# A change to a kernel

A Trainium2 kernel in raw Bass. Each change is traced through the code before it is run; then its result is given, and at the end why.

## The inputs

From the reference program:

~~~python
D_MODEL = 1024
BATCH = 1
SEQ = 512
DEPTH = 2
DEC_BATCH = 8
DEC_SEQ = 16
PAST_LEN = 256
CHUNK = 64
D_CONV = 512
N_CONV_HEADS = 8
CONV_WIDTH = 3
D_POOL = 512
POOL_WINDOWS = (2, 4, 8, 16)
N_POOL_GROUPS = len(POOL_WINDOWS)
POOL_GROUP = D_POOL // N_POOL_GROUPS
POOL_STATE = max(POOL_WINDOWS) - 1
D_MIX = D_CONV + D_POOL
D_IN = 3 * D_CONV + D_POOL
D_FF = 2816
N_MEM = 256
N_XHEADS = 4
XHEAD_DIM = D_MODEL // N_XHEADS
EPS = 1e-6
kernel_name = "hybrid_conv_pool_streaming_encoder_step"
_drawn_inputs = setup_inputs
def setup_inputs(seed: int = 0) -> dict:
    key = jax.random.key(seed)
    ks = jax.random.split(key, 24)
    nrm = lambda k, shape, s: jax.random.normal(k, shape, jnp.float32) * s
    return {
        "x_prompt": nrm(ks[0], (BATCH, SEQ, D_MODEL), 1.0),
        "x_sample": nrm(ks[1], (DEC_BATCH, DEC_SEQ, D_MODEL), 1.0),
        "mem_prompt": nrm(ks[2], (BATCH, N_MEM, D_MODEL), 1.0),
        "cache_mem_k": nrm(ks[3], (DEPTH, DEC_BATCH, N_MEM, N_XHEADS, XHEAD_DIM), 1.0),
        "cache_mem_v": nrm(ks[4], (DEPTH, DEC_BATCH, N_MEM, N_XHEADS, XHEAD_DIM), 1.0),
        "state_conv": nrm(ks[5], (DEPTH, DEC_BATCH, CONV_WIDTH - 1, D_CONV), 1.0),
        "state_pool": nrm(ks[6], (DEPTH, DEC_BATCH, POOL_STATE, D_POOL), 1.0),
        "ffn_norm": 1.0 + nrm(ks[7], (DEPTH, 2, D_MODEL), 0.05),
        "ffn_w_in": nrm(ks[8], (DEPTH, 2, D_MODEL, 2 * D_FF), D_MODEL ** -0.5),
        "ffn_w_out": nrm(ks[9], (DEPTH, 2, D_FF, D_MODEL), D_FF ** -0.5),
        "mix_norm": 1.0 + nrm(ks[10], (DEPTH, D_MODEL), 0.05),
        "mix_w_in": nrm(ks[11], (DEPTH, D_MODEL, D_IN), D_MODEL ** -0.5),
        "conv_w": nrm(ks[12], (DEPTH, CONV_WIDTH, D_CONV), CONV_WIDTH ** -0.5),
        "pool_w": nrm(ks[13], (DEPTH, N_POOL_GROUPS, POOL_GROUP, POOL_GROUP), POOL_GROUP ** -0.5),
        "pool_scale": 1.0 + nrm(ks[14], (DEPTH, D_POOL), 0.05),
        "mix_w_out": nrm(ks[15], (DEPTH, D_MIX, D_MODEL), D_MIX ** -0.5),
        "xattn_norm": 1.0 + nrm(ks[16], (DEPTH, D_MODEL), 0.05),
        "mem_norm": 1.0 + nrm(ks[17], (DEPTH, D_MODEL), 0.05),
        "xattn_wq": nrm(ks[18], (DEPTH, D_MODEL, D_MODEL), D_MODEL ** -0.5),
        "xattn_wkv": nrm(ks[19], (DEPTH, D_MODEL, 2 * D_MODEL), D_MODEL ** -0.5),
        "xattn_wo": nrm(ks[20], (DEPTH, D_MODEL, D_MODEL), D_MODEL ** -0.5),
        "final_norm": 1.0 + nrm(ks[21], (D_MODEL,), 0.05),
    }
def setup_inputs(seed=0):
    import zlib
    import numpy as np
    out = dict(_drawn_inputs(seed))
    spreads = {}
    factors = {'xattn_norm': 8.0}
    for name, (base, spread) in spreads.items():
        noise = np.random.default_rng([zlib.crc32(name.encode()), seed]).standard_normal(out[name].shape)
        drawn = base * np.exp(spread * noise) if base else spread * noise
        out[name] = __import__('jax').numpy.asarray(drawn.astype(out[name].dtype))
    for name, factor in factors.items():
        out[name] = (out[name] * factor).astype(out[name].dtype)
    return out
~~~

## The kernel

This version passes the check below. Parts that the changes do not touch are left out, as marked.

~~~python
import concourse.bass as bass
from concourse import mybir
from contextlib import ExitStack
D = 1024
P = 128
DEPTH = 2
TP, NB, TD = 512, 8, 16
T = TP + NB * TD
HT = T // 2
DC = 512
DFF = 2816
NMEM = 256
NH = 4
CW = 3
PS = 15
EPS = 1e-6
KC = D // P
# ... lines 18 to 21 left out
G_FFN, G_NEXT, G_MIX, G_ATT, G_MEM, G_PSCALE, G_CONV = (0, 8), 16, 24, 32, 40, 48, 52
# ... lines 23 to 39 left out
N_PRO = 8
# ... lines 41 to 49 left out
GROW_IN = dict(item_ready=4, item_done=4, w_hi=4, w_ready=4, raw_full0=16, raw_full1=16, gate_silu=2,
               hid_f32=2, hid_hi=2, hid_ready=2)
GROW_OUT = dict(item_ready=4, item_done=4, w_hi=4, w_ready=4, raw_full0=16, raw_full1=16)
GROW_BLOCKS = dict(w_ready=4, raw_full0=16, raw_full1=16)
GROW_PAIR = dict(k_turned=4, k_copied=4, scores_done=4, q_placed=1, nmax_dec=1, dec_exp=1, p_scaled=1, p_turned=1, p_placed=1,
                 raw_used=2, o_copied=1, o_turned=1, o_hi=1, o_placed=1, raw_full0=32, raw_full1=32, a_step=1,
                 v_step=5)
GROW_LAYER = dict(item_ready=N_LAYER, item_done=N_LAYER, w_hi=192, w_ready=192, raw_full0=56 * 16,
                  raw_full1=56 * 16, gate_silu=44, hid_f32=52, hid_hi=60, hid_ready=60, xn_hi=32, x_sq=32,
                  xn_ready=32, sq_added=28, recip_done=4, rstd_ready=4, par_ready=1, misc_loaded=48, pw_hi=1,
# ... lines 60 to 64 left out
class Counts:
    def __init__(self, eng, sems, settled, settles=False):
        self.settled = settled
        self.eng, self.sems, self.n, self.turns, self.last, self.settles = eng, sems, {}, [], None, settles
# ... lines 69 to 74 left out
    def take(self, name, n=1):
        self.n[name] = self.n.get(name, 0) + n
        self.eng.wait_ge(self.sems[name], self.value(name))
        if self.settles:
            self.settle()
    def settle(self):
        self.eng.sem_inc(self.settled, 1)
    def note(self, name, n=1):
        self.n[name] = self.n.get(name, 0) + n
    def did(self, name):
        self.note(name)
        self.last = name
    def own(self):
        if self.last:
            self.eng.wait_ge(self.sems[self.last], self.value(self.last))
    def loop(self, lo, hi, grow):
        return Turns(self, lo, hi, grow)
class Turns:
    def __init__(self, counts, lo, hi, grow):
        self.c, self.lo, self.hi, self.grow = counts, lo, hi, grow
    def __enter__(self):
        self.c.own()
        self.c.last = None
# ... lines 98 to 107 left out
    def __exit__(self, *error):
        if error[0]:
            return False
        self.c.own()
        self.c.last = None
# ... lines 113 to 118 left out
def program(nc, x_prompt, x_sample, mem_prompt, cache_k, cache_v, state_conv, state_pool, ffn_norm,
# ... lines 120 to 126 left out
    with ctx:
        def sb(name, shape, dt=f32):
            return ctx.enter_context(nc.sbuf_tensor(name, shape, dt))
        xT = sb("xT", [P, KC, T])
# ... lines 131 to 137 left out
        Mf = sb("Mf", [P, 7040])
# ... lines 139 to 143 left out
        ident = sb("ident", [P, P])
# ... lines 145 to 147 left out
        invc = sb("invc", [P, 16])
        small = sb("small", [P, 48])
        mem_rows = memT[:, :, :].rearrange("p k m -> p (k m)").rearrange("p (c d) -> p c d", c=2)
        gain_row = Mf[:, 5 * D:6 * D]
        psum = ctx.enter_context(nc.psum_tensor("psum", [P, 4096], f32))
        tmp = [Mf[:, i * T:(i + 1) * T] for i in range(4)]
        gate, val, sq = tmp[0:2], tmp[2:4], tmp[0:2]
        PX = PS + TP + NB * (PS + 16)
        UX = 2 + TP + NB * 18
        p_ext = [Mf[:, 2580 + i * 776:2580 + i * 776 + PX] for i in range(2)]
        u_ext = [Mf[:, 4132 + i * UX:4132 + (i + 1) * UX] for i in range(2)]
        sums = [Mf[:, 0:PX], Mf[:, 4132:4132 + PX]]
        pfx_pool = Mf[:, 5448:5928].rearrange("p (g b t) -> p g b t", g=4, t=PS)
        pfx_conv = Mf[:, 5928:5992].rearrange("p (g b t) -> p g b t", g=4, t=2)
        kv_st = [Mf[:, 2560 + i * 512:2560 + (i + 1) * 512].rearrange("p (c f) -> p c f", c=2) for i in range(4)]
        prob = [Mf[:, 4608 + i * 1024:4608 + (i + 1) * 1024].rearrange("p (t m) -> p t m", t=4) for i in range(2)]
        qblk, pblk = Mf[:, 0:2176], Mf[:, 2176:4352]
        k_dec = [Mf[:, 4352 + i * 1024:4352 + (i + 1) * 1024] for i in range(2)]
        p_dec, o_dec = Mf[:, 6400:6656], Mf[:, 6656:6912]
        KTp = Xflat[:, 0:4096].rearrange("p (a k m) -> p a k m", a=2, k=KC)
        memx = Xflat[:, 4096:8192].rearrange("p (a k m) -> p a k m", a=2, k=KC)
# ... lines 169 to 175 stand in the diff
            raw_used o_copied o_turned o_hi o_placed a_step v_step gain_loaded ms_made ms_read y_turned y_made y_sent""".split()
        S = {n: ctx.enter_context(nc.semaphore(n)) for n in names}
        def slot_of(n):
            return (n + N_PRO + (SHIFT if n >= I_ATT + A_WO else 0)) % 4
        def bank(s, b, lo=0, hi=512):
            return psum[:, (2 * s + b) * 512 + lo:(2 * s + b) * 512 + hi]
        def slot(s):
            return psum[:, s * 1024:(s + 1) * 1024]
        def tok(s):
            return slot(s).rearrange("p (b t) -> p b t", b=2)[:, :, 0:HT]
        def two(ap):
            return ap.rearrange("p (b t) -> p b t", b=2)
        def samples(ap, off, n):
            return ap[:, off:off + NB * n].rearrange("p (b t) -> p b t", b=NB)
        def diag(blk, c):
            return blk[:, c * 1024:c * 1024 + 1152].rearrange("p (e s) -> p e s", s=144)[:, :, 0:16]
        def raw_half(h):
            return raw[:, (h // 2) % 2, :].rearrange("p (k n) -> p k n", n=256)[:, :, (h % 2) * P:(h % 2 + 1) * P]
        def w_half(a, h):
            return W[:, a, h % 4, :].rearrange("p (k n) -> p k n", n=P)
        def done_value(l, n):
            return l * N_LAYER + (N_PRO + n + 1)
        def hidden(a, q):
            return H[:, a, q, :] if isinstance(q, int) else H[:, a, ds(q, 1), :].rearrange("p a t -> p (a t)")
        def dec_cols(a, c, n):
            return (a[:, :, TP + n * 32:TP + (n + 1) * 32] if isinstance(n, int) else a[:, :, ds(n * 32 + TP, 32)])\
                .rearrange("p (h c) (b t) -> p c b h t", c=2, b=2)[:, c]
        block = ctx.enter_context(nc.Block())
# ... lines 204 to 213 stand in the diff
                c.note(f"raw_full{u}", 16)
            def freed():
                c.take("w_ready", 2)
            def w_in(l, w, col):
                return ffn_w_in[ds(l, 1), w, :, ds(col, 256)]
            load(0, w_in(0, 0, 0))
            load(1, w_in(0, 0, DFF))
            def ffn_loads(l, w):
                for g, (k, g0) in enumerate(zip(GROUPS, GSTART)):
                    with c.loop(1 if w == 0 and g == 0 else 0, k // 2, GROW_BLOCKS) as i:
                        for u in range(2):
                            freed()
                            load(u, w_in(l, w, i * 256 + (g0 * P + u * DFF)))
                    with c.loop(0, 2, GROW_BLOCKS) as i:
                        for u in range(2):
                            freed()
# ... lines 230 to 235 left out
            def cached(cache, l, b, u):
                sp.dma_start(raw[:, u, :].rearrange("p (c d) -> p c d", c=2),
                             cache[ds(l, 1), ds(b, 1), :, :, :].rearrange("a b (c p) h d -> p (a b c) (h d)", p=P))\
                    .then_inc(S[f"raw_full{u}"], 16)
                c.note(f"raw_full{u}", 16)
# ... lines 241 to 262 left out
                        c.take("raw_used")
                        cached(cache_k, l, n * 2 + (4 + u), u)
                for u in range(2):
                    c.take("k_turned", 2)
                    cached(cache_v, l, 4 + u, u)
                for u in range(2):
                    c.take("raw_used")
                    cached(cache_v, l, 6 + u, u)
                for u in range(2):
                    c.take("raw_used")
                    load(u, wo[ds(l, 1), :, (2 + u) * 256:(3 + u) * 256])
                ffn_loads(l, 1)
                for u in range(2):
                    freed()
                    load(u, w_in(1 - l, 0, u * DFF))
        @block.gpsimd
# ... lines 279 to 290 stand in the diff
                    return (b % 4 + 1) * (rows + 16)
                pool.wait_ge(S["item_done"], done_value(l, n))
                c.settle()
                for b in range(NB):
                    pool.dma_start(s_out[ds(l, 1), b, :, col:col + 256].rearrange("a t f -> (a t) f"),
                                   stage[end(b) - rows:end(b), b // 4, :]).then_inc(S["stage_sent"], 16)
                pool.dma_start(p_out[ds(l, 1), :, :, col:col + 256].rearrange("a b t f -> (a b t) f"),
                               stage[16 - rows:16, 2, :]).then_inc(S["stage_sent"], 16)
                c.take("stage_sent", 16 * (NB + 1))
                pool.sem_inc(S["stage_free"], 1)
            with c.loop(0, DEPTH, GROW_LAYER) as l:
                for j in range(2):
                    sent(l, I_MIX + M_SP[j], pool_s_out, pool_p_out, j * 256, PS)
                for j in range(2):
                    sent(l, I_MIX + M_SC[j], conv_s_out, conv_p_out, j * 256, 2)
                pool.wait_ge(S["hid_ready"], l * GROW_LAYER["hid_ready"] + HID_Q)
                c.settle()
                nc.gpsimd.memset(qblk, 0.0).then_inc(S["dec_zeroed"], 1)
                for items, out, i0 in ((A_KB, mem_k_out, 0), (A_VB, mem_v_out, 2)):
                    for h in range(NH):
                        pool.wait_ge(S["item_done"], done_value(l, I_ATT + items[h]))
                        c.settle()
                        pool.dma_start(out[ds(l, 1), 0, :, h, :].rearrange("a (c p) d -> p (a c) d", p=P),
                                       kv_st[i0 + h % 2]).then_inc(S["kv_sent"], 16)
                        c.take("kv_sent", 16)
                        pool.sem_inc(S["k_sent"], 1)
                nc.gpsimd.memset(pblk, 0.0).then_inc(S["dec_zeroed"], 1)
            pool.wait_ge(S["item_done"], done_value(DEPTH - 1, I_FFN[1]))
            pool.dma_start(gain_row, final_norm.partition_broadcast(P)).then_inc(S["gain_loaded"], 16)
        @block.scalar
        def _(act):
            c = Counts(act, S, S["settled_act"])
            def split(h):
                if h % 2 == 0:
                    c.take(f"raw_full{(h // 2) % 2}", 16)
# ... lines 326 to 340 stand in the diff
                c.take("recip_done")
                c.own()
                nc.scalar.activation(rstd[:, :], sqsum[:, :], ACT.Sqrt).then_inc(S["rstd_ready"], 1)
                c.did("rstd_ready")
            def hidden_hi(out, v):
                c.take("hid_f32")
                c.own()
                nc.scalar.activation(out, v, ACT.Copy).then_inc(S["hid_hi"], 1)
# ... lines 349 to 354 stand in the diff
                nc.scalar.activation(Mf[:, 5 * D:6 * D], mem_rows[:, i, :], ACT.Square,
                                     accum_out=small[:, i:i + 1]).then_inc(S["mem_sq"], 1)
                c.did("mem_sq")
            act.wait_ge(S["mem_ms"], 1)
            c.own()
# ... lines 360 to 373 stand in the diff
                    if first and e == 0:
                        rms()
                    c.take("item_done")
                    c.own()
                    nc.scalar.activation(gate[e], gate[e], ACT.Silu).then_inc(S["gate_silu"], 1)
                    c.did("gate_silu")
                    split(h0 + 4 + e)
                for e in range(2):
                    c.take("item_ready")
                    c.note("item_done")
                    hidden_hi(hidden(0, q(e)), val[e])
                    split(h0 + 6 + e)
            def update(m, h, gcol=None):
                c.take("item_ready")
                c.take("item_done")
                if gcol is not None:
                    norm_part(m, gcol)
                split(h + 4)
# ... lines 392 to 409 left out
            with c.loop(0, DEPTH, GROW_LAYER) as l:
                c.own()
                act.dma_start(mrow[:, 0, :].rearrange("p (g d) -> p g d", g=4),
                              pool_w[ds(l, 1)].rearrange("a g c d -> c (a g) d")).then_inc(S["misc_loaded"], 16)
                act.dma_start(mrow[0:NB * PS, 1, :], state_pool[ds(l, 1)].rearrange("a b t f -> (a b t) f"))\
                    .then_inc(S["misc_loaded"], 16)
                act.dma_start(mrow[0:NB * 2, 2, :], state_conv[ds(l, 1)].rearrange("a b t f -> (a b t) f"))\
                    .then_inc(S["misc_loaded"], 16)
                c.take("par_ready")
                ffn(0)
                c.take("misc_loaded", 48)
                c.own()
                nc.scalar.activation(pw[:, 0, :, :], mrow[:, 0, :].rearrange("p (g f) -> p g f", g=4), ACT.Copy)\
                    .then_inc(S["pw_hi"], 1)
                c.did("pw_hi")
                c.take("item_ready")
                c.note("item_done")
                h = H_MIX
                for kind, e in MIX_STEPS:
# ... lines 429 to 432 left out
                    if kind == "W":
                        c.own()
                        nc.scalar.activation(two(H[:, 0, 4 + e, :]), tok(slot_of(n)), ACT.Copy,
                                             scale=parl[:, G_PSCALE + e:G_PSCALE + e + 1]).then_inc(S["part_hi"], 1)
                        c.did("part_hi")
                    c.note("item_done")
# ... lines 439 to 442 left out
                    if kind in "PCVB":
                        split(h + 4)
# ... lines 445 to 447 left out
                for m in range(KC):
# ... lines 449 to 452 left out
                    c.own()
                    nc.scalar.activation(H[:, 0, m, :], val[m % 2], ACT.Copy).then_inc(S["hid_hi"], 1)
                    c.did("hid_hi")
                    split(H_Q + 4 + m)
                for k in range(KC):
                    c.own()
                    nc.scalar.activation(memx[:, 0, k, :], memT[:, k, :], ACT.Copy,
                                         scale=parl[:, G_MEM + k:G_MEM + k + 1]).then_inc(S["part_hi"], 1)
                    c.did("part_hi")
                def part_hi(out, in_):
                    c.own()
                    nc.scalar.activation(out, in_, ACT.Copy).then_inc(S["part_hi"], 1)
                    c.did("part_hi")
                h = H_KV
                for kind, e in ATT_STEPS:
                    if kind == "s":
                        continue
# ... lines 470 to 474 left out
                    if kind == "V":
                        part_hi(Vp[0][:, :, e * 256:(e + 1) * 256], two(slot(s))[:, :, 0:256])
                    if kind == "S":
                        c.take("nmax_ready")
                        for t in range(4):
                            c.own()
                            last = "exp_done" if t == 3 else "a_step"
                            o = 4 + 16 * (e % 2)
                            nc.scalar.activation(prob[e % 2][:, t, :], slot(s)[:, t * 256:(t + 1) * 256], ACT.Exp,
                                                 bias=small[:, o + t:o + t + 1], scale=1.0 / 16,
                                                 accum_out=small[:, o + 4 + t:o + 5 + t]).then_inc(S[last], 1)
                            c.did(last)
                    if kind == "T":
                        part_hi(PT[:, 0, :, :], two(slot(s)))
                    if kind == "O":
                        part_hi(H[:, 0, 2 * e:2 * e + 2, 0:TP], two(slot(s)))
                    c.note("item_done")
                    if kind in "KV":
                        split(h + 4)
                        split(h + 5)
                        h += 2
                c.take("dec_zeroed", 2)
                def copy_keys(first, halves):
                    for j in halves:
# ... lines 499 to 501 left out
                        c.own()
                        nc.scalar.activation(k_dec[j % 2], slot(j % 2), ACT.Copy).then_inc(S["k_copied"], 1)
                        c.did("k_copied")
                def exps():
                    c.take("nmax_dec")
                    c.own()
                    nc.scalar.activation(p_dec, bank(2, 0, 0, 256), ACT.Exp, bias=small[:, 40:41], scale=1.0 / 16,
                                         accum_out=small[:, 41:42]).then_inc(S["dec_exp"], 1)
                    c.did("dec_exp")
                def output_hi(n):
                    c.take("o_turned")
                    for i in range(2):
                        c.own()
                        last = "o_hi" if i else "a_step"
                        nc.scalar.activation(dec_cols(H[:, 0], i, n),
                                             bank(3, 0, i * P, (i + 1) * P).rearrange("p (b h t) -> p b h t", b=2, h=4),
                                             ACT.Copy).then_inc(S[last], 1)
                        c.did(last)
# ... lines 520 to 526 left out
                c.note("scores_done", 2)
                c.note("raw_full0", 8 * 16)
                c.note("raw_full1", 8 * 16)
                for m in range(KC):
                    update(m, H_WO + m, G_FFN[1])
                ffn(1)
            act.wait_ge(S["ms_read"], 2)
            c.own()
            nc.scalar.activation(small[:, 0:5], small[:, 0:5], ACT.Sqrt).then_inc(S["rstd_ready"], 1)
            for t in range(5):
                act.wait_ge(S["y_made"], t + 1)
                dst = y_prompt[0, t * P:(t + 1) * P, :] if t < 4 else y_sample.rearrange("b t d -> (b t) d")
                act.dma_start(dst, Mf[:, t * D:(t + 1) * D]).then_inc(S["y_sent"], 16)
            act.wait_ge(S["y_sent"], 80)
        @block.vector
        def _(dve):
            c = Counts(dve, S, S["settled_dve"])
            TT = nc.vector.tensor_tensor
            def step(name="v_step"):
                c.own()
                c.did(name)
                return S[name]
            def split(h):
# ... lines 550 to 566 stand in the diff
                s = step("recip_done")
                nc.vector.reciprocal(sqsum[:, :], sqsum[:, :]).then_inc(s, 1)
            def scaled(out, n):
                s = step("item_done")
                TT(two(out), tok(slot_of(n)), two(rstd[:, :]), ALU.mult).then_inc(s, 1)
            def hidden_lo(chunk, v):
# ... lines 573 to 608 stand in the diff
                rms(n)
                c.take("rstd_ready")
            def gate_up(q, n, h0, first):
                for e in range(2):
                    if first and e == 0:
                        first_item(n - 1)
                    else:
                        c.take("item_ready")
                    scaled(gate[e], n + e)
                    split(h0 + 4 + e)
                for e in range(2):
                    c.take("item_ready")
                    scaled(val[e], n + 2 + e)
                    c.take("gate_silu")
                    s = step("hid_f32")
                    TT(val[e], val[e], gate[e], ALU.mult).then_inc(s, 1)
                    hidden_lo(q(e), val[e])
                    split(h0 + 6 + e)
            def update(m, n, h, scale, gcol=None):
                c.take("item_ready")
                s = step("item_done")
                x = xT[:, m, :].rearrange("p a (b t) -> p (a b) t", b=2) if not isinstance(m, int) else two(xT[:, m, :])
                nc.vector.scalar_tensor_tensor(out=x, in0=tok(slot_of(n)), scalar=scale, in1=x, op0=ALU.mult,
                                               op1=ALU.add).then_inc(s, 1)
                if gcol is not None:
                    lo_part(m, gcol)
                split(h + 4)
# ... lines 636 to 654 left out
            with c.loop(0, DEPTH, GROW_LAYER) as l:
# ... lines 656 to 672 left out
                nc.vector.tensor_copy(Mf[:, 5448:5928], bank(slot_of(I), 0, 0, 480)).then_inc(s, 1)
                s = step("item_done")
                nc.vector.tensor_copy(Mf[:, 5928:5992], bank(slot_of(I), 1, 0, 64)).then_inc(s, 1)
# ... lines 676 to 680 left out
                def pooled(e):
                    w = 2 << e
                    p, n = p_ext[e % 2], I + M_P[e]
                    prefixed(p, e, pfx_pool, PS)
# ... lines 685 to 687 left out
                    TT(p[:, PS:PS + HT], bank(s_, 0, 0, HT), r[:, 0:HT], ALU.mult).then_inc(s, 1)
                    s = step()
                    TT(p[:, PS + HT:PS + TP], bank(s_, 1, 0, TP - HT), r[:, HT:TP], ALU.mult).then_inc(s, 1)
                    s = step("item_done")
                    TT(samples(p, PS + TP, PS + 16)[:, :, PS:], samples(bank(s_, 1), TP - HT, 16),
                       samples(r, TP, 16), ALU.mult).then_inc(s, 1)
# ... lines 694 to 701 left out
                    o = PS - (w - 1)
                    s = step()
                    nc.vector.scalar_tensor_tensor(
                        out=samples(v, TP, 16), in0=samples(src, PS + TP, PS + 16)[:, :, o:o + 16],
                        scalar=1.0 / w, in1=samples(p, PS + TP, PS + 16)[:, :, PS:],
                        op0=ALU.mult, op1=ALU.subtract).then_inc(s, 1)
                    s = step()
                    nc.vector.scalar_tensor_tensor(out=v[:, w - 1:TP], in0=src[:, PS:PS + TP - w + 1],
                                                   scalar=1.0 / w, in1=p[:, PS + w - 1:PS + TP],
                                                   op0=ALU.mult, op1=ALU.subtract).then_inc(s, 1)
                    s = step()
                    TT(v[:, 0:w - 1], src[:, o:o + w - 1], invc[:, 0:w - 1], ALU.mult).then_inc(s, 1)
                    s = step("hid_f32")
                    TT(v[:, 0:w - 1], v[:, 0:w - 1], p[:, PS:PS + w - 1], ALU.subtract).then_inc(s, 1)
# ... lines 716 to 724 left out
                def conv(e):
# ... lines 726 to 729 left out
                    TT(u[:, 2:2 + TP], val[e % 2][:, 0:TP], gate[e % 2][:, 0:TP], ALU.mult).then_inc(s, 1)
                    s = step("v_step")
                    TT(samples(u, 2 + TP, 18)[:, :, 2:], samples(val[e % 2], TP, 16), samples(gate[e % 2], TP, 16),
                       ALU.mult).then_inc(s, 1)
                    t = p_ext[e % 2][:, 0:UX - 2]
                    for k in range(CW):
                        col = parl[:, G_CONV + 4 * k + e:G_CONV + 4 * k + e + 1]
                        s = step()
                        if k == 0:
                            nc.vector.tensor_scalar(t, u[:, 0:UX - 2], col, None, ALU.mult).then_inc(s, 1)
                        else:
                            nc.vector.scalar_tensor_tensor(out=t, in0=u[:, k:k + UX - 2], scalar=col, in1=t,
                                                           op0=ALU.mult, op1=ALU.add).then_inc(s, 1)
                def gated(e):
# ... lines 744 to 746 left out
                    TT(v[:, 0:TP], v[:, 0:TP], t[:, 0:TP], ALU.mult).then_inc(s, 1)
                    s = step("hid_f32")
                    TT(samples(v, TP, 16), samples(v, TP, 16), samples(t, 2 + TP, 18)[:, :, 0:16],
                       ALU.mult).then_inc(s, 1)
                    hidden_lo(e, v)
                h = H_MIX
                for kind, e in MIX_STEPS:
# ... lines 754 to 761 left out
                    elif kind == "p":
                        state_rows(I + M_SP[e], PS)
# ... lines 764 to 771 left out
                    elif kind == "W":
                        c.take("part_hi")
                        s = step("item_done")
                        nc.vector.scalar_tensor_tensor(out=two(H[:, 1, 4 + e, :]), in0=tok(slot_of(I + M_PW[e])),
                                                       scalar=parl[:, G_PSCALE + e:G_PSCALE + e + 1],
                                                       in1=two(Hf[:, 0, 4 + e, :]), op0=ALU.mult,
                                                       op1=ALU.subtract).then_inc(s, 1)
                    if kind in "PCVB":
                        split(h + 4)
# ... lines 781 to 789 left out
                for m in range(KC):
# ... lines 791 to 796 left out
                    split(H_Q + 4 + m)
                for k in range(KC):
                    c.take("part_hi")
                    s = step("memx_ready")
                    nc.vector.scalar_tensor_tensor(out=memx[:, 1, k, :], in0=memT[:, k, :],
                                                   scalar=parl[:, G_MEM + k:G_MEM + k + 1],
                                                   in1=memx[:, 0, k, :].bitcast(f32), op0=ALU.mult,
                                                   op1=ALU.subtract).then_inc(s, 1)
                h = H_KV
                for kind, e in ATT_STEPS:
                    if kind == "s":
                        o = 4 + 16 * (e % 2)
                        for t in range(4):
                            s = step("prob_ready" if t == 3 else "v_step")
                            nc.vector.tensor_scalar(prob[e % 2][:, t, :], prob[e % 2][:, t, :],
                                                    small[:, o + 8 + t:o + 9 + t], None, ALU.mult).then_inc(s, 1)
                        continue
# ... lines 814 to 818 left out
                    if kind == "K":
# ... lines 820 to 822 left out
                        nc.vector.tensor_copy(kv_st[e % 2], two(slot(s_))[:, :, 0:256]).then_inc(s, 1)
# ... lines 824 to 828 left out
                    elif kind == "V":
# ... lines 830 to 833 left out
                        nc.vector.tensor_copy(kv_st[2 + e % 2], two(slot(s_))[:, :, 0:256]).then_inc(s, 1)
                        s = step("item_done")
                        TT(Vp[1][:, :, e * 256:(e + 1) * 256], two(slot(s_))[:, :, 0:256],
                           Vp[0][:, :, e * 256:(e + 1) * 256].bitcast(f32), ALU.subtract).then_inc(s, 1)
                    elif kind == "S":
                        o = 4 + 16 * (e % 2)
                        s = step()
                        nc.vector.tensor_reduce(small[:, o + 12:o + 16], slot(s_).rearrange("p (t m) -> p t m", t=4),
                                                axis=AX.X, op=ALU.max).then_inc(s, 1)
                        s = step("nmax_ready")
                        nc.vector.tensor_scalar(small[:, o:o + 4], small[:, o + 12:o + 16], -1.0 / 16, None,
                                                ALU.mult).then_inc(s, 1)
                        c.take("exp_done")
                        s = step("item_done")
                        nc.vector.reciprocal(small[:, o + 8:o + 12], small[:, o + 4:o + 8]).then_inc(s, 1)
                    elif kind == "T":
                        c.take("part_hi")
                        s = step("item_done")
                        TT(PT[:, 1, :, :], two(slot(s_)), PT[:, 0, :, :].bitcast(f32), ALU.subtract).then_inc(s, 1)
                    elif kind == "O":
                        c.take("part_hi")
                        s = step("item_done")
                        TT(H[:, 1, 2 * e:2 * e + 2, 0:TP], two(slot(s_)), Hf[:, 0, 2 * e:2 * e + 2, 0:TP],
                           ALU.subtract).then_inc(s, 1)
                    if kind in "KV":
                        split(h + 4)
                        split(h + 5)
                        h += 2
                c.note("k_sent", 2)
                c.take("dec_zeroed")
                def maxima():
                    c.take("scores_done", 4)
                    s = step()
                    nc.vector.tensor_reduce(small[:, 43:44], bank(2, 0, 0, 256), axis=AX.X, op=ALU.max).then_inc(s, 1)
                    s = step("nmax_dec")
                    nc.vector.tensor_scalar(small[:, 40:41], small[:, 43:44], -1.0 / 16, None, ALU.mult)\
                        .then_inc(s, 1)
                def probabilities():
                    c.take("dec_exp")
                    s = step()
                    nc.vector.reciprocal(small[:, 42:43], small[:, 41:42]).then_inc(s, 1)
                    s = step("p_scaled")
                    nc.vector.tensor_scalar(p_dec, p_dec, small[:, 42:43], None, ALU.mult).then_inc(s, 1)
# ... lines 877 to 906 left out
                for m in range(KC):
                    update(m, I + A_WO + m, H_WO + m, 1.0, G_FFN[1])
# ... lines 909 to 911 left out
            nc.vector.tensor_scalar(small[:, 0:5], bank(3, 0, 0, 5), EPS, None, ALU.add).then_inc(s, 1)
            s = step("ms_read")
            nc.vector.reciprocal(small[:, 0:5], small[:, 0:5]).then_inc(s, 1)
            c.take("rstd_ready")
            dve.wait_ge(S["gain_loaded"], 16)
            for t in range(5):
                dve.wait_ge(S["y_turned"], t + 1)
                s = step("y_made")
                nc.vector.scalar_tensor_tensor(out=Mf[:, t * D:(t + 1) * D], in0=slot(t % 4),
                                               scalar=small[:, t:t + 1], in1=gain_row, op0=ALU.mult,
                                               op1=ALU.mult).then_inc(s, 1)
        @block.tensor
        def _(pe):
# ... lines 925 to 932 left out
            def token_item(n, h, moving, K=KC, ready=None):
                c.take("item_done")
                c.take("w_ready")
# ... lines 936 to 942 left out
                last.then_inc(S["item_ready"], 1)
                c.note("item_ready")
            def norm_item(n):
                c.take("sq_added", 7)
                norm_sum(slot_of(n))
            def norm_sum(s):
                for b in range(2):
                    last = mm(bank(s, b, 0, HT), onesd[:, :], sqsum[:, b * HT:(b + 1) * HT], start=True, stop=True)
                last.then_inc(S["item_ready"], 1)
                c.note("item_ready")
            def turn(out, in_, k=P):
                return nc.tensor.transpose(out, in_, ident[0:k, 0:k])
            def chunk_ready(name):
                at = {}
                def ready(k):
# ... lines 958 to 977 stand in the diff
            def stage_first(n, h):
                c.take("item_done", 1)
                xn = chunk_ready("xn_ready")
                token_item(n + 1, h, X[:, :, :, :], ready=xn)
                c.note("xn_ready", KC)
                norm_item(n)
            def four(n, h, moving, K=KC, ready=None):
                for m in range(4):
                    token_item(n + m, h + m, moving, K, ready if m == 0 else None)
            def ffn(w):
                h = (H_FFN0, H_FFN1)[w]
                for g, k in enumerate(GROUPS):
                    n, it = I_FFN[w] + FFN_IN[g], k // 2
                    if g == 0:
                        stage_first(n - 1, h)
                        for m in range(1, 4):
# ... lines 994 to 1002 left out
                    c.note("hid_ready", k)
                    h += KC
            with c.loop(0, DEPTH, GROW_LAYER) as l:
                ffn(0)
                I, h = I_MIX, H_MIX
                c.take("misc_loaded", 48)
                c.take("item_done")
                s = slot_of(I)
                for g in range(4):
                    turn(bank(s, 0, g * 120, (g + 1) * 120), mrow[0:120, 1, g * P:(g + 1) * P], 120)
                for g in range(4):
                    last = turn(bank(s, 1, g * 16, (g + 1) * 16), mrow[0:16, 2, g * P:(g + 1) * P], 16)
                last.then_inc(S["item_ready"], 1)
                c.note("item_ready")
                def state_item(n, ext, n0, after):
# ... lines 1018 to 1021 left out
                    for j in range(2):
                        for i in range(2):
                            turn(bank(s, 0, i * 256 + j * P, i * 256 + (j + 1) * P)[0:r],
                                 ext[j][:, n0 + TP + i * r:n0 + TP + (i + 1) * r])
                        last = turn(bank(s, 1, j * P, (j + 1) * P)[0:16, :], ext[j][:, n0 + TP - 16:n0 + TP])
                    last.then_inc(S["item_ready"], 1)
                    c.note("item_ready")
                for kind, e in MIX_STEPS:
# ... lines 1030 to 1035 left out
                    elif kind == "p":
                        state_item(I + M_SP[e], p_ext, PS, ("item_done", done_value(l, I + M_P[2 * e + 1])))
                    elif kind == "c":
                        state_item(I + M_SC[e], u_ext, 2, ("item_done", done_value(l, I + M_B[2 * e])))
                    elif kind == "W":
# ... lines 1041 to 1047 left out
                        c.note("item_ready")
# ... lines 1049 to 1055 left out
                c.note("hid_ready", 4)
# ... lines 1057 to 1062 left out
                def kv_item(n, h, ready=None):
                    c.take("item_done")
                    c.take("w_ready", 2)
# ... lines 1066 to 1074 left out
                    c.note("item_ready")
                h = H_KV
                for kind, e in ATT_STEPS:
                    if kind == "s":
                        continue
                    if kind in "KV":
                        kv_item(I + (A_KB if kind == "K" else A_VB)[e], h, mem_chunk if (kind, e) == ("K", 0) else None)
                        if (kind, e) == ("K", 0):
                            c.note("memx_ready", KC)
                        h += 2
                        continue
                    c.take("item_done")
                    s = slot_of(I + dict(k=A_TK, S=A_S, T=A_TP, O=A_PV)[kind][e])
                    if kind == "k":
                        pe.wait_ge(S["item_done"], done_value(l, I + A_KB[e]))
                        for i in range(2):
                            for m in range(2):
                                last = turn(bank(s, 0, i * 256 + m * P, i * 256 + (m + 1) * P),
                                            kv_st[e % 2][:, m, i * P:(i + 1) * P])
                    elif kind == "S":
# ... lines 1095 to 1097 left out
                        for t in range(4):
                            for i in range(2):
                                last = three_passes([slot(s)[:, t * 256:(t + 1) * 256]], i, 2,
                                                    lambda a, o: H[:, a, 2 * e + i, t * P:(t + 1) * P],
                                                    lambda a, o: KTp[:, a, 2 * e + i, :])
                    elif kind == "T":
                        c.take("prob_ready")
                        for t in range(4):
                            for m in range(2):
                                last = turn(bank(s, m, t * P, (t + 1) * P), prob[e % 2][:, t, m * P:(m + 1) * P])
# ... lines 1108 to 1115 left out
                    c.note("item_ready")
                pe.wait_ge(S["item_done"], done_value(l, I + A_PV[3]))
                def turn_keys(j):
                    if j % 2 == 0:
                        c.take(f"raw_full{j // 2}", 16)
                    for k in range(4):
                        for m in range(2):
                            f = (j % 2) * 4 + k
                            last = turn(slot(j % 2)[:, k * 256 + m * P:k * 256 + (m + 1) * P],
                                        raw[:, j // 2, m * D + f * P:m * D + (f + 1) * P])
                    last.then_inc(S["k_turned"], 1)
                    c.note("k_turned")
                def score(j):
# ... lines 1129 to 1136 left out
                    c.note("scores_done")
                def turn_probabilities():
                    c.take("p_scaled")
                    for m in range(2):
                        last = turn(bank(2, 1, m * P, (m + 1) * P), p_dec[:, m * P:(m + 1) * P])
                    last.then_inc(S["p_turned"], 1)
                    c.note("p_turned")
                def output():
                    c.take("p_placed")
                    for b in range(2):
                        c.take(f"raw_full{b}", 16)
                        for hd in range(NH):
                            e = b * NH + hd
                            for m in range(2):
                                last = mm(bank(3, 1, 0, 256), pblk[:, m * 1024 + e * P:m * 1024 + (e + 1) * P],
                                          raw[:, b, m * D + hd * 256:m * D + (hd + 1) * 256],
                                          start=(e == 0 and m == 0), stop=(e == 7 and m == 1))
                        last.then_inc(S["raw_used"], 1)
                        c.note("raw_used")
                def turn_output():
                    c.take("o_copied")
                    for i in range(2):
                        last = turn(bank(3, 0, i * P, (i + 1) * P), o_dec[:, i * P:(i + 1) * P])
                    last.then_inc(S["o_turned"], 1)
                    c.note("o_turned")
                c.n["raw_full0"] = c.n["raw_full1"] = 30 * 16
# ... lines 1163 to 1188 left out
                c.note("dec_exp")
                c.take("o_placed", 4)
                c.n["raw_full0"] = c.n["raw_full1"] = 56 * 16
# ... lines 1192 to 1195 left out
            for t in range(5):
# ... lines 1197 to 1205 left out
                for k in range(KC):
                    last = turn(slot(t % 4)[:, k * P:(k + 1) * P], xT[:, k, t * P:(t + 1) * P])
# ... lines 1208 to 1215 left out
INPUTS = ["x_prompt", "x_sample", "mem_prompt", "cache_mem_k", "cache_mem_v", "state_conv", "state_pool", "ffn_norm",
          "ffn_w_in", "ffn_w_out", "mix_norm", "mix_w_in", "conv_w", "pool_w", "pool_scale", "mix_w_out",
          "xattn_norm", "mem_norm", "xattn_wq", "xattn_wkv", "xattn_wo", "final_norm"]
OUTPUTS = [(1, TP, D), (NB, 16, D), (DEPTH, 1, NMEM, NH, 256), (DEPTH, 1, NMEM, NH, 256), (DEPTH, 1, 2, DC),
           (DEPTH, 1, PS, DC), (DEPTH, NB, 2, DC), (DEPTH, NB, PS, DC)]
# ... lines 1221 to 1235 left out
~~~

## The check

Each version is built for the chip and then run in the instruction-level simulator with its race detector on. The run must end, and the outputs must be finite and agree with the reference within bounds. A version can fail by a data race, a semaphore race, a deadlock, NaN or inf, wrong values, a read of memory that it has not written, or a refusal by the build. The simulator fills memory that was never written with NaN and refuses most reads of bytes that still belong to an earlier tile.

## Change 1, to the kernel above

~~~diff
--- before.py
+++ after.py
@@ -169,7 +169,7 @@
         PT = Xflat[:, 6144:8192].rearrange("p (a c t) -> p a c t", a=2, c=2)
         Vp = [Xflat[:, 8192:10240].rearrange("p (c f) -> p c f", c=2), Mr[:, :].rearrange("p (c f) -> p c f", c=2)]
         pw = Mr[:, 0:1024].rearrange("p (a g f) -> p a g f", a=2, g=4)
-        names = """x_loaded0 x_loaded1 x_loaded2 x_loaded3 x_loaded4 mem_loaded rows_loaded misc_loaded consts raw_full0 raw_full1 w_hi w_ready item_ready
+        names = """x_loaded0 x_loaded1 x_loaded2 x_loaded3 x_loaded4 x_copied counts_made mem_loaded rows_loaded misc_loaded consts raw_full0 raw_full1 w_hi w_ready item_ready
             item_done mem_sq mem_ms mem_rstd xn_hi x_sq xn_ready sq_added recip_done rstd_ready gate_silu hid_f32
             hid_hi hid_ready par_ready pw_hi pw_ready part_hi memx_ready exp_done prob_ready nmax_ready nmax_dec mem_scaled settled_sp settled_pool settled_act settled_dve settled_pe stage_free stage_sent
             kv_sent k_sent dec_zeroed k_turned k_copied scores_done q_placed dec_exp p_scaled p_turned p_placed
@@ -204,10 +204,10 @@
         @block.sync
         def _(sp):
             c = Counts(sp, S, S["settled_sp"], True)
-            sp.dma_start(mem_rows, mem_prompt[0].rearrange("(c p) d -> p c d", p=P)).then_inc(S["mem_loaded"], 16)
             for t in range(5):
                 src = x_prompt[0, t * P:(t + 1) * P, :] if t < 4 else x_sample.rearrange("b t d -> (b t) d")
                 sp.dma_start(Mf[:, t * D:(t + 1) * D], src).then_inc(S[f"x_loaded{t}"], 16)
+            sp.dma_start(mem_rows, mem_prompt[0].rearrange("(c p) d -> p c d", p=P)).then_inc(S["mem_loaded"], 16)
             def load(u, ap, k=KC):
                 sp.dma_start(raw[:, u, 0:k * 256].rearrange("p (k n) -> p k n", n=256),
                              ap.rearrange("a (k p) n -> p (a k) n", p=P)).then_inc(S[f"raw_full{u}"], 16)
@@ -279,12 +279,16 @@
         def _(pool):
             c = Counts(pool, S, S["settled_pool"], True)
             nc.gpsimd.memset(ident[:, :], 0.0).then_inc(S["consts"], 1)
+            pool.wait_ge(S["consts"], 1)
+            nc.gpsimd.affine_select(out=ident[:, :], in_=ident[:, :], compare_op=ALU.not_equal, fill=1.0,
+                                    base=0, pattern=[[-1, P]], channel_multiplier=1).then_inc(S["consts"], 1)
             nc.gpsimd.memset(onesd[:, :], 1.0 / D).then_inc(S["consts"], 1)
             for t in range(PS):
-                nc.gpsimd.memset(invc[:, t:t + 1], 1.0 / (t + 1)).then_inc(S["consts"], 1)
-            pool.wait_ge(S["consts"], 2 + PS)
-            nc.gpsimd.affine_select(out=ident[:, :], in_=ident[:, :], compare_op=ALU.not_equal, fill=1.0,
-                                    base=0, pattern=[[-1, P]], channel_multiplier=1).then_inc(S["consts"], 1)
+                nc.gpsimd.memset(invc[:, t:t + 1], 1.0 / (t + 1)).then_inc(S["counts_made"], 1)
+            pool.wait_ge(S["mem_rstd"], 1)
+            for i in range(2):
+                nc.gpsimd.tensor_scalar(mem_rows[:, i, :], mem_rows[:, i, :], small[:, 2 + i:3 + i], None,
+                                        ALU.mult).then_inc(S["mem_scaled"], 1)
             pool.sem_inc(S["stage_free"], 1)
             def sent(l, n, s_out, p_out, col, rows):
                 def end(b):
@@ -326,15 +330,19 @@
                 c.own()
                 nc.scalar.activation(w_half(0, h), raw_half(h), ACT.Copy).then_inc(S["w_hi"], 1)
                 c.did("w_hi")
-            def norm_part(m, gcol):
+            def hi_part(m, gcol):
                 c.own()
                 nc.scalar.activation(X[:, 0, m, :], xT[:, m, :], ACT.Copy, scale=parl[:, gcol + m:gcol + m + 1])\
                     .then_inc(S["xn_hi"], 1)
                 c.did("xn_hi")
+            def square(m):
                 c.own()
                 nc.scalar.activation(sqsum[:, :] if m == 0 else sq[m % 2], xT[:, m, :], ACT.Square)\
                     .then_inc(S["x_sq"], 1)
                 c.did("x_sq")
+            def norm_part(m, gcol):
+                hi_part(m, gcol)
+                square(m)
             def rms():
                 c.take("item_ready")
                 c.note("item_done")
@@ -349,6 +357,12 @@
                 c.did("hid_hi")
             for r0, src in parameter_rows(ffn_norm, mix_norm, xattn_norm, mem_norm, pool_scale, conv_w, final_norm):
                 act.dma_start(mrow[r0:r0 + src.shape[0], 0, 0:P], src).then_inc(S["rows_loaded"], 16)
+            for t in (1, 3):
+                act.wait_ge(S["item_ready"], t + 2)
+                c.own()
+                nc.scalar.activation(xT[:, :, t * P:(t + 1) * P], slot((t + 1) % 4).rearrange("p (k t) -> p k t", k=KC),
+                                     ACT.Copy).then_inc(S["x_copied"], 1)
+                c.did("x_copied")
             act.wait_ge(S["mem_loaded"], 16)
             for i in range(2):
                 c.own()
@@ -360,14 +374,19 @@
             nc.scalar.activation(small[:, 2:4], small[:, 2:4], ACT.Sqrt).then_inc(S["mem_rstd"], 1)
             c.did("mem_rstd")
             c.note("item_ready", N_PRO)
-            c.take("item_done", N_PRO)
+            c.take("item_done", 6)
+            c.note("item_done", 2)
             c.take("par_ready")
+            for m in range(KC):
+                hi_part(m, G_FFN[0])
+                if m % 4 == 1:
+                    split(m // 4)
+            split(2)
+            split(3)
             for m in range(KC):
                 if m >= 3:
                     act.wait_ge(S["sq_added"], m - 2)
-                norm_part(m, G_FFN[0])
-                if m % 2 == 0:
-                    split(m // 2)
+                square(m)
             def gate_up(q, h0, first):
                 for e in range(2):
                     c.take("item_ready")
@@ -550,17 +569,21 @@
                 c.take("w_hi")
                 s = step("w_ready")
                 TT(w_half(1, h), raw_half(h), w_half(0, h).bitcast(f32), ALU.subtract).then_inc(s, 1)
-            def lo_part(m, gcol):
+            def lo_only(m, gcol):
                 c.take("xn_hi")
                 s = step("xn_ready")
                 nc.vector.scalar_tensor_tensor(out=X[:, 1, m, :], in0=xT[:, m, :],
                                                scalar=parl[:, gcol + m:gcol + m + 1],
                                                in1=X[:, 0, m, :].bitcast(f32), op0=ALU.mult,
                                                op1=ALU.subtract).then_inc(s, 1)
+            def add_square(m):
                 c.take("x_sq")
                 if m:
                     s = step("sq_added")
                     TT(sqsum[:, :], sqsum[:, :], sq[m % 2], ALU.add).then_inc(s, 1)
+            def lo_part(m, gcol):
+                lo_only(m, gcol)
+                add_square(m)
             def rms(n):
                 s = step("item_done")
                 nc.vector.tensor_scalar(two(sqsum[:, :]), tok(slot_of(n)), EPS, None, ALU.add).then_inc(s, 1)
@@ -573,36 +596,40 @@
                 c.take("hid_hi")
                 s = step("hid_ready")
                 TT(hidden(1, chunk), v, hidden(0, chunk).bitcast(f32), ALU.subtract).then_inc(s, 1)
-            dve.wait_ge(S["consts"], 3 + PS)
             dve.wait_ge(S["item_ready"], 1)
             s = step("item_done")
             nc.vector.tensor_copy(par[:, :], bank(0, 0, 0, N_PAR)).then_inc(s, 1)
             s = step("par_ready")
             nc.vector.tensor_copy(parl[:, 0:KC], par[:, 0:KC]).then_inc(s, 1)
+            for t in range(5):
+                if t % 2:
+                    dve.wait_ge(S["x_copied"], t // 2 + 1)
+                    dve.sem_inc(S["item_done"], 1)
+                    c.note("item_done")
+                    continue
+                dve.wait_ge(S["item_ready"], t + 2)
+                s = step("item_done")
+                nc.vector.tensor_copy(xT[:, :, t * P:(t + 1) * P],
+                                      slot((t + 1) % 4).rearrange("p (k t) -> p k t", k=KC)).then_inc(s, 1)
             dve.wait_ge(S["mem_sq"], 2)
             s = step("v_step")
             nc.vector.tensor_scalar(small[:, 2:4], small[:, 0:2], 1.0 / D, EPS, ALU.mult, ALU.add).then_inc(s, 1)
             s = step("mem_ms")
             nc.vector.reciprocal(small[:, 2:4], small[:, 2:4]).then_inc(s, 1)
-            dve.wait_ge(S["mem_rstd"], 1)
-            for i in range(2):
-                s = step("mem_scaled")
-                nc.vector.tensor_scalar(mem_rows[:, i, :], mem_rows[:, i, :], small[:, 2 + i:3 + i], None,
-                                        ALU.mult).then_inc(s, 1)
-            dve.wait_ge(S["item_ready"], 3)
+            for m in range(KC):
+                lo_only(m, G_FFN[0])
+                if m % 4 == 1:
+                    split(m // 4)
+            dve.wait_ge(S["item_ready"], N_PRO)
             for i in range(2):
                 s = step("item_done")
                 nc.vector.tensor_copy(memT[:, :, i * P:(i + 1) * P],
-                                      slot(1 + i).rearrange("p (k t) -> p k t", k=KC)).then_inc(s, 1)
-            for t in range(5):
-                dve.wait_ge(S["item_ready"], t + 4)
-                s = step("item_done")
-                nc.vector.tensor_copy(xT[:, :, t * P:(t + 1) * P],
-                                      slot((t + 3) % 4).rearrange("p (k t) -> p k t", k=KC)).then_inc(s, 1)
+                                      slot(2 + i).rearrange("p (k t) -> p k t", k=KC)).then_inc(s, 1)
+            split(2)
+            split(3)
             for m in range(KC):
-                lo_part(m, G_FFN[0])
-                if m % 2 == 0:
-                    split(m // 2)
+                add_square(m)
+            dve.wait_ge(S["counts_made"], PS)
             c.n["item_ready"] = N_PRO
             def first_item(n):
                 c.take("item_ready", 2)
@@ -958,20 +985,21 @@
                     at.setdefault(k, c.value(name, k + 1))
                     pe.wait_ge(S[name], at[k])
                 return ready
-            pe.wait_ge(S["consts"], 3 + PS)
+            pe.wait_ge(S["consts"], 3)
             pe.wait_ge(S["rows_loaded"], 16 * PARAM_LOADS)
             turn(bank(0, 0, 0, N_PAR), mrow[0:N_PAR, 0, 0:P], N_PAR).then_inc(S["item_ready"], 1)
+            for t in range(5):
+                pe.wait_ge(S[f"x_loaded{t}"], 16)
+                if t >= 3:
+                    pe.wait_ge(S["item_done"], t - 2)
+                for k in range(KC):
+                    last = turn(slot((t + 1) % 4)[:, k * P:(k + 1) * P], Mf[:, t * D + k * P:t * D + (k + 1) * P])
+                last.then_inc(S["item_ready"], 1)
             pe.wait_ge(S["mem_scaled"], 2)
+            pe.wait_ge(S["item_done"], 4)
             for i in range(2):
                 for k in range(KC):
-                    last = turn(slot(1 + i)[:, k * P:(k + 1) * P], mem_rows[:, i, k * P:(k + 1) * P])
-                last.then_inc(S["item_ready"], 1)
-            for t in range(5):
-                pe.wait_ge(S[f"x_loaded{t}"], 16)
-                if t:
-                    pe.wait_ge(S["item_done"], t)
-                for k in range(KC):
-                    last = turn(slot((t + 3) % 4)[:, k * P:(k + 1) * P], Mf[:, t * D + k * P:t * D + (k + 1) * P])
+                    last = turn(slot(2 + i)[:, k * P:(k + 1) * P], mem_rows[:, i, k * P:(k + 1) * P])
                 last.then_inc(S["item_ready"], 1)
             c.note("item_ready", N_PRO)
             c.note("item_done", N_PRO - 4)
~~~

### Trace

1. Hunks in order.
- Names: adds semaphores `x_copied` and `counts_made`.
- Sync: the `mem_rows` load moves behind the five x loads into `Mf[:, t*D:(t+1)*D]`.
- Pool: `affine_select` on `ident` moves up behind a wait on `consts` >= 1. The `invc` memsets count in `counts_made`. Pool takes over scaling `mem_rows` and increments `mem_scaled`.
- ACT: `norm_part` splits into `hi_part` and `square`. ACT copies tiles t=1 and t=3 from PSUM to `xT`. The prologue takes `item_done` 6, notes 2, and the splits move.
- DVE: `lo_part` splits into `lo_only` and `add_square`. DVE copies t=0, 2, 4 and for odd t does `dve.sem_inc(S["item_done"], 1)`. The memory copies come last.
- PE: x turns come first, in slots 1,2,3,0,1; memory turns follow in slots 2,3. Waits are renumbered.

2. Constants. Pool: memset `ident` gives `consts` 1, wait >= 1, `affine_select` gives 2, memset `onesd` gives 3. Only the first memset can meet the wait at 1. PE waits `consts` >= 3, so `ident` and `onesd` are both complete. The removed DVE wait covered `invc` as well; `dve.wait_ge(S["counts_made"], PS)` stands before the layer loop that reads `invc`. All 15 memsets raise that semaphore, so this closes.

3. Does Pool's scaling see loaded data and a finished factor? ACT waits `mem_loaded` 16, squares `mem_rows` into `small[:, 0:2]`, DVE makes `small[:, 2:4]`, and ACT's Sqrt raises `mem_rstd`. Pool waits `mem_rstd` >= 1. The load and both squares precede that through the chain of `mem_sq`, `mem_ms` and `c.own()`. The operands are SBUF fp32 with a [P,1] scalar and no PSUM, so Pool may reach them. PE waits `mem_scaled` >= 2, and only these two instructions increment it.

4. `mem_rows` is a view of `memT`. Could DVE's copy into `memT` destroy rows that PE has yet to turn? DVE waits `item_ready` >= `N_PRO` = 8. The increments are parameters 1, x tiles 2 to 6, memory 7 and 8. Eight needs both memory turns, so the alias is safe.

5. The numbering of `item_ready`. DVE t=0 waits 2, t=2 waits 4, t=4 waits 6; ACT t=1 waits 3 and t=3 waits 5. These are PE's increments, which land in program order since matmuls complete in order. Slots `(t+1) % 4` agree on all sides: 1,2,3,0,1.

6. `Mf` reuse. ACT's memory square writes `Mf[:, 5120:6144]`, beyond the x rows that end at 5120. `square(m)` writes `Mf[:, 0:1280]` only after ACT's `c.take("item_done", 6)`. Six is the t=4 copy, and its predecessors are waited on by DVE's `own` at value 5, so every x turn has been read.

7. Squares. m=0 writes `sqsum`, m=1 `sq[1]`, m=2 `sq[0]`. m=3 reuses `sq[1]` after `sq_added` >= 1, which is the m=1 add. m=7 waits 5, the m=5 add. DVE's `add_square(m)` takes `x_sq` in turn. The buffers hold.

8. Splits. ACT does half 0 at m=1, half 1 at m=5, then 2 and 3; DVE does the same order against `w_hi` 1 to 4. `raw_full0` is taken at 0 and `raw_full1` at 2. DVE's `w_ready` and `xn_ready` are on separate semaphores and keep counting normally.

9. Deadlock question. ACT's t=1 and t=3 copies need only PE. DVE's odd trips need ACT. PE's t=3 needs `item_done` 1 and t=4 needs 2. The memory chain runs DVE 6, ACT squares done, `mem_ms`, `mem_rstd`, Pool, PE, DVE. ACT's squares from m=3 wait on `sq_added`, which follows DVE's memory copies, and those need none of the `square(m)` calls. No cycle appears.

10. Now `item_done`. Its intended meaning is one count per item: parameters 1, t0 2, t1 3, t2 4, t3 5, t4 6. The odd counts come from `dve.sem_inc`. What precedes that instruction for t=1? The step for `par_ready` waits `item_done` >= 1, and the step for t=0 waits `par_ready` >= 1. Then t=0's `tensor_copy` reads slot 1 and will raise `item_done` when it completes. DVE next does `dve.wait_ge(S["x_copied"], 1)` and `dve.sem_inc(S["item_done"], 1)`. There is no `c.own()` between, so nothing on DVE waits for the t=0 copy.

11. Does `x_copied` >= 1 imply the t=0 copy is over? ACT's copy waits `item_ready` >= 3, which PE raises after turning t=1. PE waits for no `item_done` at t=0, 1 or 2, since the wait is under `if t >= 3`. So ACT's copy of slot 2 is independent of DVE's copy of slot 1.

12. The Trainium skill's PSUM page says that the sequencer waits only for dispatch of earlier engine instructions, so an increment on a sequencer instruction may fire with the work in flight. `sem_inc` is not attached to the copy. The t=1 increment can therefore bring `item_done` from 1 to 2 before the t=0 copy does.

13. Who waits at 2? PE at t=4: `pe.wait_ge(S["item_done"], t - 2)`, value 2, then turns into slot 1, banks 2 and 3. That wait is meant for the t=0 copy, which reads exactly those banks, but the t=1 `sem_inc` can also meet it. PE's other waits at that point are `x_loaded4` and `item_done` >= 1 from t=3; neither covers the t=0 copy. If `sem_inc` comes first, PE overwrites slot 1 under DVE's read.

14. The other values. PE's t=3 wait at 1: DVE waited for the parameter copy before the later increments, so only that copy meets it. DVE's t=2 `own` waits 3, needing both increments. The t=3 `sem_inc` may likewise overtake the t=2 copy, so value 4 is ambiguous. PE's memory wait >= 4 follows `mem_scaled`, which lies behind DVE's `own` at 6, so no harm arises there. From 5 upward `own` settles matters.

15. Weighing. Build rules, initialisation and progress closed. The one fault is PE's wait for `item_done` >= 2, which two unordered increments can meet; the bank overlap on slot 1 is its consequence. In typical timing the t=0 copy starts an item earlier than ACT's t=1 copy and probably ends first, so values and NaN should stay sound. The doubt is whether the detector treats a DVE `sem_inc` as ordered behind the preceding DVE copy. The kernel's own use of `c.own()` between dependent DVE steps suggests that completion is not taken for granted. The forecast is a semaphore race on `item_done`, with the data race on slot 1 behind it.

Verdict before the run: it fails with a semaphore race (chance of passing: 33 in 100).

### Result

The version failed with a semaphore race.

~~~text
SemaphoreRace: DVE (I-3787) increments semaphore 116:item_done from 2 to 3 and is not ordered after PE (I-7236)'s wait for it >= 2, which can be met by DVE (I-3785) (incremented it to 2) and also by this update: on hardware the wait may pass after either.
~~~

## Trying a fix

Steps 10 to 13 found it: I-3787 is `dve.sem_inc` for t=1, I-3785 likely the t=0 copy, and I-7236 PE's wait for `item_done` >= 2 at t=4. Step 14's t=3 increment has the same slip; one `c.own()` before `sem_inc` orders both.

~~~diff
--- before.py
+++ after.py
@@ -605,4 +605,5 @@
                 if t % 2:
                     dve.wait_ge(S["x_copied"], t // 2 + 1)
+                    c.own()
                     dve.sem_inc(S["item_done"], 1)
                     c.note("item_done")
~~~

With `c.own()` the t=1 increment follows a wait at 2 and the t=3 increment a wait at 4, so each comes after the increments that PE counts. The t=0, t=2 and t=4 copies need no DVE count beyond their own, so no cycle arises, and no count changes. The remaining risk is a second fault hidden in the reordered prologue, perhaps around the left-out lines, though the waits there appear to close. Chance of passing: 86 in 100.

The patched version passed the check.

The run confirms that `c.own()` before `sem_inc` closes the race; the patched version was not run on a chip. It cures the fault and gives up no overlap between DVE copies, because the t=2 and t=4 `own` already waited for the earlier count. So "need no DVE count beyond their own" is true only if the bare increments are included: t=2 waits at 3, t=4 at 5. The values of these waits rest on `Counts.value`, whose lines are left out, and what the try says of the left-out waits cannot be read from the printed code.

## Why change 1 failed

For a wait for at least a count, where each increment adds 1 as on `item_done`, an increment that the wait did not count must be ordered after the wait or after the counted increments (the detector's rule). Before the change, DVE's attached copies made these counts, each behind `step`'s `own`.

On a chip the same overtaking is possible: PE would write banks 2 and 3 under DVE's read, a `PSUM_COLLISION` by the PSUM page. Not run; usual timing probably hides it.

The trace in hindsight. Steps 10 to 13 decided it, and they hold. Recounted: parameters 1, t0 to t4 giving 2 to 6, so I-3785 is the t=0 copy; `item_ready` 1+5+2=8; slots 1,2,3,0,1; m=7's wait of 5 on the m=5 add.

The result settles step 15's doubt: a DVE `sem_inc` is not taken as ordered behind the preceding DVE copy. The data race that step 15 put behind it was not reported. Nor was step 14's ambiguity at value 4, which by that step did no harm to PE; in the patched version the t=2 copy makes 4 and the t=3 `sem_inc` follows it. Step 15's "probably ends first" is a guess about timing, not run on a chip; its inference from the kernel's use of `c.own()` agrees with the result.

To carry over. For a wait for at least a count, where each increment adds 1, check that each increment which it did not count is ordered after the wait or after the increments which it counted; otherwise a wait aimed at an earlier increment can be met by a later one. A bare `sem_inc` does not wait for its own engine's earlier instructions to complete, so where the order rests on them the engine must wait for them first.
